# A change to a kernel

A Trainium2 kernel in raw Bass. Each change is traced through the code before it is run; then its result is given, and at the end why.

## The inputs

From the reference program:

~~~python
D_MODEL = 1024
BATCH = 1
SEQ = 256
DEPTH = 2
DEC_BATCH = 8
DEC_SEQ = 1
PAST_LEN = 2048
PAGE_SIZE = 128
N_EVEN = (DEPTH + 1) // 2
N_ODD = DEPTH // 2
ALPHA = (2 * DEPTH) ** 0.25
BETA = (8 * DEPTH) ** -0.25
LN_EPS = 1e-5
MIX_WIDTH = D_MODEL
A_HEADS = 4
A_DK = 128
A_DV = 128
A_WIDTH = A_HEADS * A_DV
A_CHUNK = 64
B_WIDTH = MIX_WIDTH - A_WIDTH
POOL_SIZES = (2, 4, 8, 16)
B_GROUPS = len(POOL_SIZES)
B_GW = B_WIDTH // B_GROUPS
POOL_CTX = max(POOL_SIZES) - 1
IN_A_WIDTH = 2 * A_HEADS * A_DK + 2 * A_WIDTH + B_WIDTH
C_HEADS = 16
C_KV_HEADS = 2
C_GROUP = C_HEADS // C_KV_HEADS
C_HD = 64
WINDOW = 128
C_SCALE = C_HD ** -0.5
IN_C_WIDTH = (C_HEADS + 2 * C_KV_HEADS) * C_HD
N_MEM = 256
M_HEADS = 4
M_HD = D_MODEL // M_HEADS
M_SCALE = M_HD ** -0.5
PEER_HEADS = 8
N_KEYS = 128
N_EXPERTS = N_KEYS * N_KEYS
PEER_DQ = 256
PEER_TOPK = 16
PEER_BLOCK = 128
kernel_name = 'hybrid_hgrn2_pool_swa_peer_step'
F32 = jnp.float32
~~~

The reference program's inputs, by name, type and shape:

~~~text
x_prompt: float32 [1, 256, 1024]
x_sample: float32 [8, 1, 1024]
mem_prompt: float32 [1, 256, 1024]
state_hgrn: float32 [1, 8, 4, 128, 128]
state_pool: float32 [1, 8, 15, 512]
cache_swa_k: float32 [1, 8, 128, 2, 64]
cache_swa_v: float32 [1, 8, 128, 2, 64]
cache_mem_k: float32 [2, 8, 256, 4, 256]
cache_mem_v: float32 [2, 8, 256, 4, 256]
w_in_a: float32 [1, 1024, 2560]
hgrn_gamma: float32 [2, 512]
hgrn_norm_g: float32 [1, 512]
pool_w: float32 [1, 4, 128, 128]
pool_scale: float32 [1, 512]
w_out_a: float32 [1, 1024, 1024]
w_in_c: float32 [1, 1024, 1280]
attn_sinks: float32 [1, 16]
w_out_c: float32 [1, 1024, 1024]
mem_wq: float32 [2, 1024, 1024]
mem_wkv: float32 [2, 1024, 2048]
mem_wo: float32 [2, 1024, 1024]
peer_wq: float32 [2, 1024, 2048]
peer_subkeys: float32 [2, 8, 2, 128, 128]
peer_u: float32 [2, 16384, 1024]
peer_v: float32 [2, 16384, 1024]
ln_g: float32 [2, 3, 1024]
ln_b: float32 [2, 3, 1024]
~~~

## The kernel

This version passes the check below. Parts that the changes do not touch are left out, as marked.

~~~python
from contextlib import ExitStack
import concourse.bass as bass
from concourse import mybir
F32 = mybir.dt.float32
F32R = mybir.dt.float32r
F16 = mybir.dt.float16
U32 = mybir.dt.uint32
ALU = mybir.AluOpType
ACT = mybir.ActivationFunctionType
AX = mybir.AxisListType.X
P = 128
D = 1024
DC = D // P
TP = 256
TS = 8
T = TP + TS
TX = T + 2
LAYERS = 2
# ... lines 19 to 22 left out
CHUNK = 64
LEVELS = tuple(1 << i for i in range(6))
# ... lines 25 to 28 left out
HD = 64
MH = 4
MHD = 256
NMEM = 256
PH = 8
TOPK = 16
NKEYS = 128
LOWEST = -3.0e38
SLOTS = 4
HC = DC // 2
# ... lines 39 to 46 left out
        step = Step(nc, io, top)
# ... lines 48 to 61 left out
class Step:
    def __init__(self, nc, io, top):
# ... lines 64 to 78 left out
        self.ps = top.enter_context(nc.psum_tensor("banks", [P, 8, 512], F32))
# ... lines 80 to 88 left out
        self.v_split = nc.alloc_semaphore("v_half_slab_split")
# ... lines 90 to 100 left out
        for layer in range(LAYERS):
# ... lines 102 to 126 left out
    def sem(self, name):
        s = self.nc.alloc_semaphore(name)
        self.layer_sems.append(s)
        return s
    def link(self, engine, name, instruction, wait=True):
        sem = {"vector": self.vector_done, "scalar": self.scalar_done, "gpsimd": self.gpsimd_done}[name]
        self.count[name] += 1
        instruction.then_inc(sem, 1)
        if wait:
            engine.wait_ge(sem, self.count[name])
# ... lines 137 to 139 left out
    def slot_free(self, sp, n):
# ... lines 141 to 145 left out
        else:
            sp.wait_ge(self.u_product if kind == "u" else self.v_split, 2 * (k + 1))
# ... lines 148 to 160 left out
    def open_attention(self, layer, ctx):
        self.attention_at = (self.nc.sbuf_base + 31) // 32 * 32
        self.q = self.sb(f"query_T{layer}", [P, DC, T], ctx=ctx)
        self.mem_k = self.sb(f"mem_k_T{layer}", [P, DC, NMEM], ctx=ctx)
        self.mem_v = self.sb(f"mem_v{layer}", [P, NMEM // P, D], ctx=ctx)
    def open_caches(self, layer, ctx):
        self.cache = [self.sb(f"cache_k_T{layer}", [P, TS, DC, NMEM], ctx=ctx),
                      self.sb(f"cache_v{layer}", [P, TS, NMEM // P, D], ctx=ctx)]
# ... lines 169 to 174 left out
    def load_values(self, sp, layer, b, part):
        sp.dma_start(self.cache[1][:, b], self.io["cache_v"][layer, b]).then_inc(self.values_loaded[part], 16)
# ... lines 177 to 180 left out
            def _(sp):
                sp.wait_ge(self.stored, 16 * self.stores)
# ... lines 183 to 192 stand in the diff
            else:
                act.wait_ge(step.product_done, step.product_count(n - 2))
        cs = slice(g * HC, (g + 1) * HC)
        nc.scalar.activation(step.slab_hi[:, (k + 1) % 2, cs], step.slab(n)[:, cs], ACT.Copy).then_inc(step.slab_hi_ready, 1)
def split_low(step, engine, n, halves):
    nc, k = step.nc, step.split_number[n]
    for g in halves:
        cs = slice(g * HC, (g + 1) * HC)
# ... lines 201 to 204 left out
def slabs_split(step, pool, n, halves=(0,)):
    for g in halves:
        pool.wait_ge(step.slab_lo_ready[g], step.split_number[n] + 1)
def product(step, pe, n, bank, s_part=None, operand=None, width=T, between=None, s_from=0, s_ahead=None):
    nc, k = step.nc, step.split_number[n]
    xh, xl = operand or step.operand
    wh, wl = step.slab_hi[:, (k + 1) % 2], step.ring_lo[:, n % SLOTS]
    out = step.ps[:, bank, 0:width]
    for c in range(DC):
        if c % HC == 0:
            pe.wait_ge(step.slab_lo_ready[c // HC], k + 1)
        if s_part is not None and c >= s_from:
            pe.wait_ge(s_part, c + 1 - s_from)
        if s_ahead is not None and c < s_from:
            pe.wait_ge(s_ahead, c + 1)
        nc.tensor.matmul(out, wh[:, c, :], xh[:, c, :], start=(c == 0), stop=False)
        nc.tensor.matmul(out, wh[:, c, :], xl[:, c, :], start=False, stop=False)
        last = nc.tensor.matmul(out, wl[:, c, :], xh[:, c, :], start=False, stop=(c == DC - 1))
        if c == HC - 1:
            last.then_inc(step.half_product_done, 1)
        if between is not None and c == between[0]:
            between[1]()
    last.then_inc(step.product_done, 1)
QUERY_BANKS = 6
MEAN_BANK, VAR_BANK = 6, 7
class Fold:
    def __init__(self, step, layer, which, count, room, split=0, chunks=0, operand=None, first_bank=3, mixed=(None, None)):
        self.operand, self.first_bank = operand or step.operand, first_bank
        self.mixed_written, self.ahead_split = mixed
        self.step, self.layer, self.which, self.count, self.split, self.chunks = step, layer, which, count, split, chunks
        self.base = step.used
        self.query = self.base + DC
        number_slabs(step, self.base, DC + count)
        self.tag = tag = f"{'mixer' if which == 0 else 'cross'}_{layer}"
        self.sub = layer * 3 + which
        part = lambda n, k: room[:, n * T:(n + k) * T]
        self.squares = part(0, DC).rearrange("p (c t) -> p c t", c=DC)
        self.total, self.square_sum, self.minus_mean = part(DC, 1), part(DC + 1, 1), part(DC + 2, 1)
        self.rstd_q = part(DC + 3, 1)
        self.columns = room[:, (DC + 4) * T:(DC + 4) * T + 2 * count].rearrange("p (k w) -> p k w", w=2)
        self.mixed_hi = step.sem(f"mixed_chunk_hi_ready_{tag}")
        self.mixed_lo = step.sem(f"mixed_chunk_split_{tag}")
        self.res = step.sem(f"residual_chunk_ready_{tag}")
        self.added = step.sem(f"residual_chunk_added_{tag}")
        self.scaled_hi = step.sem(f"scaled_chunk_hi_ready_{tag}")
        self.scaled_lo = step.sem(f"scaled_chunk_split_{tag}")
        self.mean = step.sem(f"mean_ready_{tag}")
        self.centred = step.sem(f"centred_chunk_ready_{tag}")
        self.squared = step.sem(f"squared_chunk_ready_{tag}")
        self.summed = step.sem(f"squares_added_{tag}")
        self.var = step.sem(f"variance_ready_{tag}")
        self.std = step.sem(f"deviation_ready_{tag}")
        self.rstd_ready = step.sem(f"reciprocal_ready_{tag}")
        self.cols = step.sem(f"query_scale_shift_columns_copied_{tag}")
        self.read = step.sem(f"query_chunk_read_{tag}")
        self.corrected = step.sem(f"query_chunk_corrected_{tag}")
        self.shifted = step.sem(f"query_chunk_shifted_{tag}")
# ... lines 262 to 267 left out
    def tensor(self, pe, late=None):
        step, nc = self.step, self.step.nc
        mean, var = step.ps[:, MEAN_BANK, 0:T], step.ps[:, VAR_BANK, 0:T]
# ... lines 271 to 276 left out
        for j in range(DC):
            if j >= 3:
                pe.wait_ge(self.res, j - 2)
            product(step, pe, self.base + j, j % 3, self.mixed_lo if j == 0 and self.chunks < DC else None, self.operand,
                    between=late if j == 0 else None, s_from=self.chunks, s_ahead=self.ahead_split if j == 0 else None)
# ... lines 282 to 294 left out
    def scalar(self, act, result, scale, after, before_last=None):
        step, nc = self.step, self.step.nc
# ... lines 297 to 319 left out
        def shift(k):
# ... lines 321 to 351 left out
    def vector(self, dve, result, scale, after, ready=None):
        step, nc = self.step, self.step.nc
# ... lines 354 to 415 left out
        step, nc = self.step, self.step.nc
# ... lines 417 to 431 left out
def attention_to_peer_query(step, layer, block):
    nc, io, ps = step.nc, step.io, step.ps
    L = f"_{layer}"
# ... lines 435 to 441 left out
    step.big = at("expert_activations", [P, NKEYS, T], 0)
# ... lines 443 to 455 left out
    nothing = lambda n: None
# ... lines 457 to 461 left out
    with ExitStack() as c1:
        room = step.squares[:].rearrange("p c t -> p (c t)")[:, 0:2 * D]
# ... lines 464 to 696 left out
        def _(dve):
# ... lines 698 to 723 left out
            nc.vector.tensor_reduce(ssm[:, 0:1], ps[:, 6, 0:NMEM], AX, ALU.max, negate=True).then_inc(s_sm, 1)
# ... lines 725 to 753 left out
class MemoryProducts:
    def __init__(self, step, layer, base, mem, bank):
        self.step, self.base, self.mem, self.bank_of = step, base, mem, bank
        self.values_T = None
        self.read = step.sem(f"memory_chunk_copied{layer}")
        self.copied = step.sem(f"memory_value_chunk_copied{layer}")
        self.turned = step.sem(f"memory_value_chunk_transposed{layer}")
    def bank(self, k):
        return self.step.ps[:, self.bank_of + k % 2, :]
# ... lines 763 to 769 stand in the diff
        nc = self.step.nc
        pe.wait_ge(self.copied, k - DC + 1)
        for m in range(NMEM // P):
            last = nc.tensor.transpose(self.bank(k)[:, NMEM + m * P:NMEM + (m + 1) * P],
                                       self.values_T[:, k % 2, m * P:(m + 1) * P], self.step.ident)
        last.then_inc(self.turned, 1)
    def copy(self, act, k):
        step, nc = self.step, self.step.nc
        act.wait_ge(step.product_done, step.product_count(self.base + k))
        if k < DC:
            nc.scalar.activation(step.mem_k[:, k, :], self.bank(k)[:, 0:NMEM], ACT.Copy).then_inc(self.read, 1)
        else:
            nc.scalar.activation(self.values_T[:, k % 2, :], self.bank(k)[:, 0:NMEM], ACT.Copy).then_inc(self.copied, 1)
    def copy_transposed(self, act, k):
        if k < DC:
            return
        step, nc = self.step, self.step.nc
        act.wait_ge(self.turned, k - DC + 1)
        out = step.mem_v[:, :, (k - DC) * P:(k - DC + 1) * P]
        nc.scalar.activation(out, self.bank(k)[:, NMEM:2 * NMEM].rearrange("p (m f) -> p m f", m=NMEM // P),
                             ACT.Copy).then_inc(self.read, 1)
def hgrn_pool_mixer(step, layer):
    nc, io, ps = step.nc, step.io, step.ps
    H4 = HEADS_A
    NP, NS = H4 * TP, H4 * TS
    base = step.used
    with ExitStack() as ctx:
# ... lines 797 to 816 left out
        mem, mem_lo = step.pair("memory_T", [P, DC, NMEM], "memory_lo", [P, DC, NMEM], ctx)
# ... lines 818 to 823 left out
        NB = 3
# ... lines 825 to 841 left out
        def difference(dve, i):
            if i >= NB:
                dve.wait_ge(s_pd, 2 + i - NB + 1)
            half = LEVELS[i]
# ... lines 846 to 867 left out
        memory = MemoryProducts(step, layer, base + 20, (mem_hi, mem_lo), 4)
        memory.values_T = values_T
        with ExitStack() as c1, nc.Block("mixer_in", no_gpsimd_drain=True) as block:
# ... lines 871 to 1000 left out
            def _(dve):
# ... lines 1002 to 1016 left out
                def level_mask(i):
                    half = (LEVELS + (CHUNK,))[i]
                    halves = lambda ap: ap.rearrange("p (n two t) -> p n two t", two=2, t=half)
# ... lines 1020 to 1023 left out
                def decays(n):
# ... lines 1025 to 1030 left out
                    elif n <= H4:
                        cols = slice((n - 1) * TP, n * TP)
# ... lines 1033 to 1069 left out
        base = step.used
        with ExitStack() as c1, nc.Block("mixer_attention", no_gpsimd_drain=True) as block:
            NL = len(LEVELS)
            att, part = lf[:, 0:NP], out_h[:, 0:NP]
# ... lines 1074 to 1076 left out
            sums = sb("sample_window_sums", [P, H4, TS], c1)
# ... lines 1078 to 1126 left out
            def _(sp):
                for k in range(2 * DC):
# ... lines 1129 to 1133 left out
                    if k < DC:
                        sp.wait_ge(memory.read, k + 1)
# ... lines 1136 to 1142 left out
                sp.wait_ge(memory.read, 2 * DC)
                step.store(sp, io["mem_v_out"][layer], step.mem_v[:])
            @block.tensor
# ... lines 1146 to 1152 stand in the diff
                    if k:
                        pe.wait_ge(s_kv, k)
# ... lines 1155 to 1247 left out
                memory_pair(15)
                memory.transpose(pe, 2 * DC - 1)
# ... lines 1250 to 1258 stand in the diff
                                         scale=psc[:, g:g + 1]).then_inc(s_pc, 1)
                act.wait_ge(s_rT, 1)
# ... lines 1261 to 1303 left out
            def _(pool):
# ... lines 1305 to 1325 left out
                for g in range(H4):
                    low(7 + g, (0, 1))
                    shift = 1 << g
# ... lines 1329 to 1345 left out
            def _(dve):
                link = lambda ins, wait=True: step.link(dve, "vector", ins, wait)
                def masked(n, bank, mask):
# ... lines 1349 to 1355 left out
                    half = CHUNK if n == 1 else LEVELS[n - 2]
# ... lines 1357 to 1434 left out
def window_mixer(step, layer, block):
    nc, io, ps = step.nc, step.io, step.ps
    base = step.used
    with ExitStack() as ctx:
# ... lines 1439 to 1447 left out
        mem, mem_lo = step.pair("memory_T1", [P, DC, NMEM], "memory_lo1", [P, DC, NMEM], ctx)
# ... lines 1449 to 1458 left out
        with ExitStack():
# ... lines 1460 to 1489 left out
            def _(act):
                for j in range(12):
# ... lines 1492 to 1497 left out
                    if j < 8:
                        bank = ps[:, j % 4 if j else TokenNorm.FIRST_BANK, 0:T]
                        ins = nc.scalar.activation(step.q[:, j, :], bank, ACT.Copy, scale=HD ** -0.5)
                    elif j < 10:
                        ins = nc.scalar.activation(kT[:, j - 8, :], ps[:, j % 4, 0:T], ACT.Copy)
                    else:
                        ins = nc.scalar.activation(v_T[:, j - 10, :], ps[:, j % 4, 0:T], ACT.Copy)
                    ins.then_inc(s_cp, 1)
        step.used += 12
        base = step.used
        with ExitStack() as c1:
            NB = 3
# ... lines 1510 to 1538 left out
            s_xc = step.sem("window_mixed_chunk_hi_ready")
            s_xs = step.sem("window_mixed_chunk_split")
            step.mixed_split = (s_oc, s_xs)
            between = ps[:, 5, 0:P]
            xh, xl = step.operand
            memory = MemoryProducts(step, layer, base, (mem_hi, mem_lo), 6)
# ... lines 1545 to 1586 left out
            def _(pe):
# ... lines 1588 to 1621 left out
                def sample(h):
                    if h in SAMPLE_AT:
                        pe.wait_ge(s_oc, h - 2)
                    if h == SAMPLE_AT[0]:
# ... lines 1626 to 1628 left out
                        each_pair(own_q, kx, between).then_inc(s_ss, 1)
                    elif h == SAMPLE_AT[1]:
                        pe.wait_ge(s_sp, 1)
                        nc.tensor.transpose(between, ss[:], step.ident).then_inc(s_spt, 1)
                    elif h == SAMPLE_AT[2]:
                        pe.wait_ge(s_spc, 1)
                        pe.wait_ge(s_vrow, 16)
                        each_pair(own_p, vx, between).then_inc(s_so, 1)
                    elif h == SAMPLE_AT[3]:
                        pe.wait_ge(s_sor, 1)
                        nc.tensor.transpose(between, rows_o[:], step.ident).then_inc(s_soT, 1)
# ... lines 1640 to 1646 left out
                        last = nc.tensor.transpose(ps[0:b - a, 4 + kv, t * P:(t + 1) * P], v_T[:, kv, a:b], step.ident)
                    last.then_inc(s_vT, 1)
                pe.wait_ge(s_ml, 4)
# ... lines 1650 to 1657 stand in the diff
                    if h in SAMPLE_AT:
                        pe.wait_ge((s_se, s_spc, s_sor, s_sx)[SAMPLE_AT.index(h)], 1)
                    if h:
                        values(h - 1)
                memory.transpose(pe, 2 * DC - 1)
                values(HEADS_C - 1)
            @block.vector
            def _(dve):
                link = lambda ins, wait=True: step.link(dve, "vector", ins, wait)
                dve.wait_ge(late, 32)
                link(nc.vector.tensor_scalar(nsnk[:], snk[:], -1.0, None, ALU.mult))
                def head_scores(h):
# ... lines 1670 to 1673 left out
                    nc.vector.tensor_tensor(sc[:, b, :], ps[:, h % 2, 0:3 * P], step.masks, ALU.add).then_inc(s_mk, 1)
# ... lines 1675 to 1729 left out
            def _(act):
# ... lines 1731 to 1744 left out
                def sample(h):
# ... lines 1746 to 1749 left out
                    elif h == SAMPLE_AT[1]:
# ... lines 1751 to 1753 left out
                        nc.scalar.activation(own, between.rearrange("p (a w r) -> p a w r", w=4, r=8), ACT.Copy).then_inc(s_spc, 1)
                    elif h == SAMPLE_AT[2]:
                        act.wait_ge(s_so, 1)
                        nc.scalar.activation(rows_o[:], between, ACT.Copy).then_inc(s_sor, 1)
                def chunk_high(c):
                    act.wait_ge(s_sx, 1)
                    act.wait_ge(s_oc, 2 * c + 2)
                    nc.scalar.activation(xh[:, c, :], step.mixed[:, c, :], ACT.Copy).then_inc(s_xc, 1)
                for h in range(HEADS_C):
# ... lines 1763 to 1767 left out
                                                 ACT.Copy).then_inc(s_vc, 1)
                            nc.scalar.activation(vs[:, kv, :], ps[0:TS, 4 + kv, TP:TP + P], ACT.Copy).then_inc(s_vc, 1)
# ... lines 1770 to 1779 stand in the diff
                    elif h == HEADS_C - 1:
                        for c in range(CHUNKS_AHEAD // 2, CHUNKS_AHEAD):
                            chunk_high(c)
                memory.copy_transposed(act, 2 * DC - 1)
# ... lines 1784 to 1786 left out
def peer(step, layer, block, query):
    nc, io, ps = step.nc, step.io, step.ps
    L = f"_{layer}"
    with ExitStack() as ctx:
# ... lines 1791 to 1797 left out
        ahead += (nc.alloc_sbuf_tensor_at("u_hi" + L, [P, 4, HC, P], F32R, offset=address),
# ... lines 1799 to 1804 left out
        over, step.layer_sems = step.layer_sems, []
        peer_down(step, layer, block, big, rows, gates, ahead, read, gated, over)
PLAIN = 48
GROUP = 4
# ... lines 1809 to 1817 left out
def peer_up(step, layer, block, big, qT, scratch, query_part, row_index, row_gate, ahead):
    nc, io, ps = step.nc, step.io, step.ps
    L = f"_{layer}"
    base = step.used
# ... lines 1822 to 1833 left out
    NB = 3
# ... lines 1835 to 1838 left out
    with ExitStack() as c1:
# ... lines 1840 to 1850 left out
        cols = late[:, 0:NB * GROUP * P // 2].bitcast(F16).rearrange("p (b k n) -> p b k n", b=NB, k=GROUP)
# ... lines 1852 to 1886 left out
        def _(pool):
            def split(i, s, first=False):
                for g in range(2):
                    pool.wait_ge(s_hi, 2 * (SLOTS * i + s) + g + 1)
                    buf = (2 * s + g) % 4
                    part = first_hi if first and s < 2 else hi
# ... lines 1893 to 1902 left out
        def _(pe):
# ... lines 1904 to 1924 left out
            def up(i, s, first, late=None):
# ... lines 1926 to 1934 left out
                part = first_hi if first and s < 2 else hi
# ... lines 1936 to 2051 left out
        def _(dve):
# ... lines 2053 to 2060 left out
            part = take(PH * TOPK, U32).rearrange("p (h n) -> p h n", h=PH)
# ... lines 2062 to 2181 left out
            for n in range(PLAIN, NKEYS):
# ... lines 2183 to 2193 left out
                if n == NKEYS - 2:
                    dve.wait_ge(s_wh, 1)
                    nc.vector.tensor_tensor(wl[:], big[:, 0, 0:TP], wh[:].bitcast(F32), ALU.subtract)
                    for g in range(2):
                        dve.wait_ge(s_vh, g + 1)
                        nc.vector.tensor_tensor(first_v_lo[:, chunks_of(g), :], step.slab(v_slot)[:, chunks_of(g), :],
                                                hi[:, g].bitcast(F32), ALU.subtract).then_inc(step.v_split, 1)
    step.used += NKEYS
    return s_g, s_wm
# ... lines 2203 to 2216 stand in the diff
    assert not in_pair(n)
    return n - sum(in_pair(m) for m in range(n))
def buffer_of(k):
    return k % 2 if k < WHOLE_FROM else (2 - (k - WHOLE_FROM)) % 3
# ... lines 2221 to 2227 left out
def peer_down(step, layer, block, big, row_index, row_gate, ahead, s_read, s_gated, over):
    nc, io, ps = step.nc, step.io, step.ps
    L = f"_{layer}"
    base = step.used
    vb = step.slabs[base][1]
    HALF = D // 2
    NG = TOPK // 2
    NB = 4
    room = step.squares[:].rearrange("p c t -> p (c t)")
    dense = room[:, 0:NKEYS * TS]
    own = room[:, 1536:1536 + NG * 32].rearrange("p (j n) -> p j n", n=32)
    hidden = room[:, 1808:1808 + NG]
    token_of = room[:, 1816:1816 + TS]
    group_of = room[:, 1824:1824 + TS]
    small = lambda t: (room[:, 2048 + 20 * t:2060 + 20 * t], room[:, 2060 + 20 * t:2062 + 20 * t],
                       room[:, 2062 + 20 * t:2063 + 20 * t], room[:, 2063 + 20 * t:2064 + 20 * t])
    flat = big[:].rearrange("p n t -> p (n t)")
# ... lines 2245 to 2251 stand in the diff
        first_hi = ahead[2][:, 0:2].rearrange("p b c m -> p (b c m)")
        first_lo = ahead[3][:].rearrange("p c m -> p (c m)")
# ... lines 2254 to 2257 left out
        assert v_at + 2 * 4 * HALF * 4 <= step.operand_end
        hi, lo = (nc.alloc_sbuf_tensor_at(f"v_{name}" + L, [P, 4, HALF], F32R, offset=v_at + k * 4 * HALF * 4)
                  for k, name in enumerate(("hi", "lo")))
        third_at = step.x_at + (w_at - step.x_at) % SAME_PLACE
        assert third_at + 4 * HALF * 4 <= step.x_at + DC * T * 4
        third_hi, third_lo = (nc.alloc_sbuf_tensor_at(f"third_v_{name}" + L, [P, 2, HALF], F32R, offset=third_at + k * 2 * HALF * 4)
                              for k, name in enumerate(("hi", "lo")))
        flat2 = lambda part: part.rearrange("p b f -> p (b f)")
        v_hi_of = lambda k: third_hi[:] if buffer_of(k) == 2 else hi[:, 2 * buffer_of(k):2 * buffer_of(k) + 2, :]
        v_lo_of = lambda k: third_lo[:] if buffer_of(k) == 2 else lo[:, 2 * buffer_of(k):2 * buffer_of(k) + 2, :]
        w_hi_of = lambda k: ahead[0][:] if buffer_of(k) == 2 else wh[:, buffer_of(k), :]
        w_lo_of = lambda k: ahead[1][:] if buffer_of(k) == 2 else wl[:, buffer_of(k), :]
# ... lines 2270 to 2297 left out
        s_wl = step.sem("w_lo_ready" + L)
# ... lines 2299 to 2305 left out
        s_gate = step.sem("decoded_hidden_gated" + L)
        s_own = step.sem("own_columns_ready" + L)
# ... lines 2308 to 2313 stand in the diff
        s_var = step.sem("decoded_variance_ready" + L)
        def token_round(r):
# ... lines 2316 to 2319 left out
        def _(sp):
            def refill(n):
                k = single(n)
                sp.wait_ge(step.v_split, 2 * (vb + k + 1 - SLOTS))
                sp.dma_start(step.ring[:, k % SLOTS, :], io["v"][layer * P + n]).then_inc(step.slab_ready[k % SLOTS], 16)
            def pair_load(pair):
# ... lines 2326 to 2329 left out
                else:
                    sp.wait_ge(s_wl, PASSED - 1)
# ... lines 2332 to 2347 left out
        def _(pool):
            pool.wait_ge(step.v_split, 2 * vb + 2)
# ... lines 2350 to 2372 left out
        def _(act):
            def high(n):
                step.wait_slab(act, base + n)
                for g in range(2):
                    if n >= 2:
                        act.wait_ge(s_y, 2 * n + g - 3)
                    if g:
                        nc.scalar.activation(w_hi_of(n), big[:, n, 0:TP], ACT.Copy).then_inc(s_wh, 1)
                    nc.scalar.activation(v_hi_of(n)[:, g, :], step.ring[:, n % SLOTS, g * HALF:(g + 1) * HALF],
                                         ACT.Copy).then_inc(s_hi, 1)
            def whole_high(n):
# ... lines 2384 to 2387 left out
                nc.scalar.activation(flat2(v_hi_of(k)), step.ring[:, k % SLOTS, :], ACT.Copy).then_inc(s_hi, 2)
                nc.scalar.activation(w_hi_of(k), big[:, n, 0:TP], ACT.Copy).then_inc(s_wh, 1)
# ... lines 2390 to 2396 left out
            def first_half_high(pair):
                act.wait_ge(s_pl[0], 16 * (pair + 1))
                used(pair, 1)
                nc.scalar.activation(pair_hi[:, 4, :], pair_v[:, 0, 0:HALF], ACT.Copy).then_inc(s_pvh, 1)
# ... lines 2401 to 2414 left out
            for n in range(1, MIXED_FROM):
                if n < WHOLE_FROM:
# ... lines 2417 to 2424 left out
                if n == SUM_FROM:
                    act.wait_ge(s_val, NG // NB)
# ... lines 2427 to 2433 stand in the diff
                        nc.scalar.activation(z[t][:, g * HALF:(g + 1) * HALF], ps[0:b - a, 5, :], ACT.Copy,
                                             scale=ALPHA).then_inc(s_xc, 1)
                if n == DECODED_STD_AT:
                    act.wait_ge(s_var, 1)
                    stats, mv, std, shift = small(2)
                    nc.scalar.activation(std[0:TS], mv[0:TS, 1:2], ACT.Sqrt, bias=step.eps[0:TS]).then_inc(s_std, 1)
            act.wait_ge(s_ys, 1)
            act.wait_ge(s_wl, PASSED - 1)
# ... lines 2442 to 2460 left out
        def _(dve):
            def w_low(n):
                k = single(n)
                dve.wait_ge(s_wh, k)
                nc.vector.tensor_tensor(w_lo_of(k), big[:, n, 0:TP], w_hi_of(k).bitcast(F32), ALU.subtract).then_inc(s_wl, 1)
            def low(n):
                for g in range(2):
# ... lines 2468 to 2470 left out
                    nc.vector.tensor_tensor(v_lo_of(n)[:, g, :], step.ring[:, n % SLOTS, g * HALF:(g + 1) * HALF],
                                            v_hi_of(n)[:, g, :].bitcast(F32), ALU.subtract).then_inc(step.v_split, 1)
            def whole_low(n):
# ... lines 2474 to 2476 left out
                nc.vector.tensor_tensor(flat2(v_lo_of(k)), step.ring[:, k % SLOTS, :], flat2(v_hi_of(k)).bitcast(F32),
                                        ALU.subtract).then_inc(step.v_split, 2)
# ... lines 2479 to 2481 left out
            def sums_of_two(pair):
# ... lines 2483 to 2485 left out
                halves = pair_v[:].rearrange("p s (g f) -> p (s g) f", g=2)
                nc.vector.tensor_tensor(pair_sum[:, 0:2, :], halves[:, 0:4:3, :], halves[:, 1:2, :].to_broadcast([P, 2, HALF]),
                                        ALU.add).then_inc(s_t13, 1)
            def w_sums(pair):
# ... lines 2490 to 2495 left out
                nc.vector.tensor_tensor(ws[:, 5, :], a11, ws[:, 4, :], ALU.add).then_inc(s_ws, 1)
                dve.wait_ge(s_ws, 4 * pair + 3)
                nc.vector.tensor_tensor(ws[:, 6, :], a12, ws[:, 5, :], ALU.subtract).then_inc(s_ws, 1)
            def sums_of_more(pair):
                dve.wait_ge(s_t13, pair + 1)
                used(pair, 6)
                nc.vector.tensor_tensor(pair_sum[:, 2, :], pair_sum[:, 1, :], pair_v[:, 0, 0:HALF], ALU.add).then_inc(s_t2, 1)
                dve.wait_ge(s_t2, pair + 1)
                used(pair, PER_PAIR)
                nc.vector.tensor_tensor(pair_sum[:, 3, :], pair_sum[:, 2, :], pair_v[:, 1, 0:HALF], ALU.add).then_inc(s_t4, 1)
# ... lines 2506 to 2513 left out
            for n in range(1, MIXED_FROM):
                if n < WHOLE_FROM:
# ... lines 2516 to 2522 left out
                if n == OWN_AT:
                    dve.wait_ge(s_hid, 16 * NG)
                    dve.wait_ge(s_tab, 1)
                    nc.vector.tensor_tensor(hidden, hidden, row_gate[:], ALU.mult).then_inc(s_gate, 1)
                    dve.wait_ge(s_gate, 1)
# ... lines 2528 to 2544 stand in the diff
                    nc.vector.tensor_scalar(z[2], z[2], mv[:, 0:1], std, ALU.subtract, ALU.mult).then_inc(norm.decoded, 1)
            two, more = slice(0, 2), slice(2, 4)
            for pair in range(PAIRS):
                n, m = MIXED_FROM + CYCLE * pair, PAIRS_FROM + CYCLE * pair
                whole_low(n)
                pair_v_low(pair, slice(4, 5), pair_v[:, 0, 0:HALF], 1)
# ... lines 2551 to 2554 left out
                pair_v_low(pair, slice(5, 7), pair_v[:, 1, :], 2)
                whole_low(n + 3)
                w_sums(pair)
                pair_w_low(pair, slice(0, 1), big[:, m, 0:P], 1)
                pair_w_low(pair, slice(1, 3), big[:, m + 1, 0:TP], 2)
                pair_v_low(pair, more, flat2(pair_sum[:, more, :]), 4)
                pair_v_low(pair, two, flat2(pair_sum[:, two, :]), 3)
                pair_w_low(pair, slice(3, PER_PAIR), flat2(ws[:, 3:PER_PAIR, :]), 3)
            def join():
# ... lines 2564 to 2566 left out
                def add(out, a, b, op, after=0):
# ... lines 2568 to 2590 left out
        def _(pe):
            def down(n):
                k, first = single(n), n == 0
                if not first:
                    pe.wait_ge(s_wl, k)
                for g in range(2):
                    pe.wait_ge(step.v_split, 2 * (vb + k) + g + 1)
                    if first:
                        pe.wait_ge(s_read, NKEYS - 1 + g)
                        pe.wait_ge(s_gated, NKEYS - 1 + g - FIRST_GATED)
                        half = slice(g * HALF, (g + 1) * HALF)
# ... lines 2602 to 2604 left out
                    for t in range(2):
                        bank, ts = ps[:, 2 * t + g, :], slice(t * P, (t + 1) * P)
# ... lines 2607 to 2610 left out
            def down_pair(pair):
                w_split = {"a11": 1, "a12": 2, "a22": 2, "s1": 3, "s2": 3, "s3": 3, "s4": 3}
                v_split = {"b11": 1, "b21": 2, "b22": 2, "t1": 4, "t3": 4, "t2": 3, "t4": 3}
                for w, v, k in PAIR_PRODUCTS:
                    pe.wait_ge(s_pwl, 3 * pair + w_split[w])
                    pe.wait_ge(s_pvl, 4 * pair + v_split[v])
# ... lines 2617 to 2630 left out
            def add_groups():
                pe.wait_ge(s_part, 2)
                for g in range(2):
                    last = nc.tensor.matmul(ps[0:TS, (4, 6)[g], :], group_of, got[:, 0, g * HALF:(g + 1) * HALF],
                                            start=True, stop=True)
                last.then_inc(s_ys, 1)
            def token_transposes(r):
                t, g, a, b = token_round(r)
                if r:
                    pe.wait_ge(s_xc, r)
                for k in range(HC):
                    last = nc.tensor.transpose(ps[0:b - a, 5, k * P:(k + 1) * P], step.x[:, g * HC + k, a:b], step.ident)
                last.then_inc(s_xt, 1)
            for n in range(PAIRS_FROM):
                down(n)
                if n in VALUES_AT:
                    values(VALUES_AT.index(n))
                if n == SUM_FROM + 1:
# ... lines 2649 to 2682 stand in the diff
        self.halves = [slice(g * HALF, (g + 1) * HALF) for g in range(2)]
# ... lines 2684 to 2690 stand in the diff
        self.std = step.sem("token_deviation_ready" + L)
        self.shift = step.sem("token_shift_ready" + L)
        self.normed_a = step.sem("token_half_normed_scalar" + L)
        self.normed_v = step.sem("token_half_normed_vector" + L)
        self.turned = step.sem("normed_chunk_transposed" + L)
        self.xv = step.sem("x_chunk_ready_vector" + L)
        self.xa = step.sem("x_chunk_ready_scalar" + L)
        self.hi_a = step.sem("x_chunk_hi_ready_scalar" + L)
        self.hi_v = step.sem("x_chunk_hi_ready_vector" + L)
        self.lo_p = step.sem("x_chunk_lo_ready_gpsimd" + L)
        self.lo_v = step.sem("x_chunk_lo_ready_vector" + L)
# ... lines 2702 to 2707 left out
    def sync(self, sp):
        step = self.step
        if self.next_slab is None:
# ... lines 2711 to 2713 left out
                step.store(sp, step.io["y"][:, 2 * c:2 * c + 2, :], step.x[:, 2 * c:2 * c + 2, :])
    def vector(self, dve):
# ... lines 2716 to 2743 stand in the diff
                                ALU.mult).then_inc(self.normed_v, 1)
        def low(c):
# ... lines 2746 to 2748 left out
        for c in range(DC // 2):
            j = 2 * c + 1
            dve.wait_ge(self.turned, j + 1)
            nc.vector.tensor_scalar(step.x[:, j, :], self.bank(j), self.g(j), self.b(j), ALU.mult, ALU.add).then_inc(self.xv, 1)
            if self.next_slab is not None:
# ... lines 2754 to 2757 left out
        if self.next_slab is not None:
            low(DC // 2 - 1)
    def tensor(self, pe):
        step, nc, z = self.step, self.step.nc, self.z
# ... lines 2762 to 2769 left out
        low_half, high_half = range(HC), range(HC, DC)
        pe.wait_ge(self.decoded, 1)
        decoded(low_half)
        for r in range(KEEP_BUSY):
# ... lines 2774 to 2780 stand in the diff
        pe.wait_ge(self.normed_v, 1)
        turn(1, low_half)
        pe.wait_ge(self.normed_a, 3)
        turn(1, high_half)
        if self.next_slab is None:
            return
        n = self.next_slab
# ... lines 2788 to 2802 left out
    def scalar(self, act):
        step, nc, z = self.step, self.step.nc, self.z
        xh, xl = step.operand
        def deviation(t):
            stats, mv, std, shift = self.small(t)
            act.wait_ge(self.var, t + 1)
            nc.scalar.activation(std, mv[:, 1:2], ACT.Sqrt, bias=step.eps).then_inc(self.std, 1)
        def normed(t, halves):
            stats, mv, std, shift = self.small(t)
            act.wait_ge(self.shift, t + 1)
            for g in halves:
                half = z[t][:, self.halves[g]]
                nc.scalar.activation(half, half, ACT.Identity, scale=std, bias=shift).then_inc(self.normed_a, 1)
# ... lines 2816 to 2831 left out
        step, nc = self.step, self.step.nc
# ... lines 2833 to 2875 left out
def kernel(**inputs):
# ... lines 2877 to 2899 left out
    part = [w[:, i * 512:(i + 1) * 512] for i in (0, 1, 3, 2, 4)]
    first = (part, [wc[:, :nq]] + dup)
    outs = (a["w_out_a"][0], a["w_out_c"][0])
    cols = []
    for layer in range(LAYERS):
# ... lines 2905 to 2922 left out
    io = {k: nc.dram_tensor(f"in_{k}", v.shape, F32, kind="ExternalInput").ap() for k, v in arrays.items()}
    for k, shape in _OUTS.items():
        io[k] = nc.dram_tensor(f"out_{k}", shape, F32, kind="ExternalOutput").ap()
# ... lines 2926 to 2943 left out
~~~

## The check

Each version is built for the chip and then run in the instruction-level simulator with its race detector on. The run must end, and the outputs must be finite and agree with the reference within bounds. A version can fail by a data race, a semaphore race, a deadlock, NaN or inf, wrong values, a read of memory that it has not written, or a refusal by the build. The simulator fills memory that was never written with NaN and refuses most reads of bytes that still belong to an earlier tile.

## Change 1, to the kernel above

~~~diff
--- before.py
+++ after.py
@@ -183,10 +183,10 @@
 def number_slabs(step, first, count):
     for n in range(first, first + count):
         step.split_number.setdefault(n, len(step.split_number))
-def split_high(step, act, n):
+def split_high(step, act, n, halves=range(2)):
     nc, k = step.nc, step.split_number[n]
     step.wait_slab(act, n)
-    for g in range(2):
+    for g in halves:
         if n - 2 in step.split_number:
             if g == 0:
                 act.wait_ge(step.half_product_done, step.split_number[n - 2] + 1)
@@ -763,7 +763,8 @@
     def product(self, pe, k):
         if k >= 2:
             pe.wait_ge(self.read, k - 1)
-        product(self.step, pe, self.base + k, self.bank_of + k % 2, None, self.mem, NMEM)
+        product(self.step, pe, self.base + k, self.bank_of + k % 2, None, self.mem, NMEM,
+                between=(HC, lambda: self.transpose(pe, k - 1)))
     def transpose(self, pe, k):
         if k < DC:
             return
@@ -1146,7 +1147,6 @@
             def _(pe):
                 def memory_pair(k):
                     memory.product(pe, k)
-                    memory.transpose(pe, k - 1)
                 def outer(k):
                     pe.wait_ge(s_row, 1)
                     pe.wait_ge(s_dg, k // 4 + 1)
@@ -1250,9 +1250,10 @@
             @block.scalar
             def _(act):
                 def high_and_copy(k):
-                    split_high(step, act, base + k + 2)
+                    split_high(step, act, base + k + 2, (0,))
+                    memory.copy_transposed(act, k - 1)
                     memory.copy(act, k)
-                    memory.copy_transposed(act, k - 1)
+                    split_high(step, act, base + k + 2, (1,))
                 def pool_copy(g):
                     act.wait_ge(s_py, g + 1)
                     nc.scalar.activation(step.mixed[:, H4 + g, :], ps[:, 6, 0:T], ACT.Copy,
@@ -1650,8 +1651,6 @@
                 for h in range(HEADS_C):
                     sample(h)
                     memory.product(pe, h)
-                    if h:
-                        memory.transpose(pe, h - 1)
                     if h + 2 < HEADS_C:
                         scores(h + 2)
                     transposes(h)
@@ -1770,10 +1769,11 @@
                     if h:
                         head_copy(h - 1)
                     sample(h)
-                    split_high(step, act, base + h + 2)
-                    memory.copy(act, h)
+                    split_high(step, act, base + h + 2, (0,))
                     if h:
                         memory.copy_transposed(act, h - 1)
+                    memory.copy(act, h)
+                    split_high(step, act, base + h + 2, (1,))
                     if h == HEADS_C - 2:
                         for c in range(CHUNKS_AHEAD // 2):
                             chunk_high(c)
@@ -2203,14 +2203,14 @@
 FIRST_GATED = next(n for n in range(NKEYS) if groups_before(n))
 SAME_PLACE = 512
 OWN_AT, VALUES_AT, SUM_FROM = 10, (12, 18), 22
-DECODED_STD_AT, DECODED_NORM_AT = 30, 31
+DECODED_ADD_AT, DECODED_STATS_AT, DECODED_STD_AT, DECODED_NORM_AT = 29, 31, 34, 35
 CYCLE = 6
 PAIRS_FROM, PAIRS_END = 40, 124
 PAIRS = (PAIRS_END - PAIRS_FROM) // CYCLE
 SINGLES = NKEYS - 2 * PAIRS
 MIXED_FROM = PAIRS_FROM - CYCLE + 2
 JOINED_AT = PAIRS_END - CYCLE + 4
-WHOLE_FROM = 27
+WHOLE_FROM = 28
 def in_pair(n):
     return PAIRS_FROM <= n < PAIRS_END and (n - PAIRS_FROM) % CYCLE < 2
 def single(n):
@@ -2245,7 +2245,8 @@
     z = [flat[:, 0:D], flat[:, D:2 * D], flat[0:TS, 2 * D:3 * D]]
     FREED = -(-3 * D // T)
     TOKENS_AT = (13, 16, 19, 21, 23, 25)
-    norm = TokenNorm(step, layer, z, small, base + SINGLES if layer + 1 < LAYERS else None)
+    norm = TokenNorm(step, layer, z, small, base + SINGLES if layer + 1 < LAYERS else None,
+                     (room[:, 2048:2060], room[:, 2088:2112]))
     with ExitStack() as c1:
         got_at = (nc.sbuf_base + 31) // 32 * 32
         got = step.sb("gathered_rows" + L, [P, NB, D], ctx=c1)
@@ -2308,6 +2309,7 @@
         s_val = step.sem("decoded_values_added" + L)
         s_part = step.sem("decoded_parts_copied" + L)
         s_ys = step.sem("decoded_output_ready" + L)
+        s_ya = step.sem("decoded_output_added" + L)
         s_xt = step.sem("x_tokens_transposed" + L)
         s_xc = step.sem("x_tokens_copied" + L)
         s_std = step.sem("decoded_deviation_ready" + L)
@@ -2427,7 +2429,7 @@
                     for g in range(2):
                         nc.scalar.activation(got[:, 0, g * HALF:(g + 1) * HALF], ps[:, 6 + g, :], ACT.Copy).then_inc(s_part, 1)
                 for r in range(6):
-                    if n == TOKENS_AT[r] + 1:
+                    if n == TOKENS_AT[r] + 2:
                         t, g, a, b = token_round(r)
                         act.wait_ge(s_xt, r + 1)
                         act.wait_ge(s_wl, FREED - 1)
@@ -2528,17 +2530,21 @@
                     dve.wait_ge(s_zero, 1)
                     nc.vector.tensor_tensor(own[:, :, 0:TS], hidden.unsqueeze(2).to_broadcast([P, NG, TS]),
                                             token_of.unsqueeze(1).to_broadcast([P, NG, TS]), ALU.mult).then_inc(s_own, 1)
-                if n == SUM_FROM + 5:
-                    dve.wait_ge(s_xc, 6)
-                    dve.wait_ge(s_ys, 1)
-                    link = lambda ins: step.link(dve, "vector", ins)
-                    stats, mv, std, shift = (part[0:TS] for part in small(2))
-                    for g in range(2):
-                        half = z[2][:, g * HALF:(g + 1) * HALF]
-                        link(nc.vector.tensor_tensor(half, half, ps[0:TS, (4, 6)[g], :], ALU.add))
-                        last = nc.vector.bn_stats(stats[:, 6 * g:6 * g + 6], half)
-                    link(last)
-                    nc.vector.bn_aggr(mv, stats).then_inc(s_var, 1)
+                link = lambda ins: step.link(dve, "vector", ins)
+                stats, mv, std, shift = (part[0:TS] for part in small(2))
+                decoded_half = lambda g: z[2][:, g * HALF:(g + 1) * HALF]
+                for g in range(2):
+                    if n == DECODED_ADD_AT + g:
+                        dve.wait_ge(s_xc, 6)
+                        dve.wait_ge(s_ys, 1)
+                        nc.vector.tensor_tensor(decoded_half(g), decoded_half(g), ps[0:TS, (4, 6)[g], :],
+                                                ALU.add).then_inc(s_ya, 1)
+                    if n == DECODED_STATS_AT + g:
+                        dve.wait_ge(s_ya, g + 1)
+                        last = nc.vector.bn_stats(stats[:, 6 * g:6 * g + 6], decoded_half(g))
+                        if g:
+                            link(last)
+                            nc.vector.bn_aggr(mv, stats).then_inc(s_var, 1)
                 if n == DECODED_NORM_AT:
                     dve.wait_ge(s_std, 1)
                     link(nc.vector.reciprocal(std, std))
@@ -2649,34 +2655,36 @@
                     add_groups()
                 if n in TOKENS_AT:
                     token_transposes(TOKENS_AT.index(n))
-            pe.wait_ge(s_var, 1)
+            pe.wait_ge(s_ya, 2)
             for pair in range(PAIRS):
                 down_pair(pair)
                 for j in range(2, CYCLE):
                     down(PAIRS_FROM + CYCLE * pair + j)
             for n in range(PAIRS_END, NKEYS - 2):
                 down(n)
-            for t in range(2):
+            for t, g, cols in norm.LAST_PIECES:
                 for n in (NKEYS - 2, NKEYS - 1):
                     k = single(n)
-                    if t == 0:
+                    if t == 0 and g == 0:
                         pe.wait_ge(s_wl, k)
                         pe.wait_ge(step.v_split, 2 * (vb + k + 1))
-                    for g in range(2):
-                        bank, ts = ps[:, 2 * t + g, :], slice(t * P, (t + 1) * P)
-                        nc.tensor.matmul(bank, w_hi_of(k)[:, ts], v_hi_of(k)[:, g, :], start=False, stop=False)
-                        nc.tensor.matmul(bank, w_lo_of(k)[:, ts], v_hi_of(k)[:, g, :], start=False, stop=False)
-                        last = nc.tensor.matmul(bank, w_hi_of(k)[:, ts], v_lo_of(k)[:, g, :], start=False,
-                                                stop=(n == NKEYS - 1))
-                        if n == NKEYS - 1:
-                            last.then_inc(norm.tile_done, 1)
+                    bank, ts = ps[:, 2 * t + g, cols], slice(t * P, (t + 1) * P)
+                    nc.tensor.matmul(bank, w_hi_of(k)[:, ts], v_hi_of(k)[:, g, cols], start=False, stop=False)
+                    nc.tensor.matmul(bank, w_lo_of(k)[:, ts], v_hi_of(k)[:, g, cols], start=False, stop=False)
+                    last = nc.tensor.matmul(bank, w_hi_of(k)[:, ts], v_lo_of(k)[:, g, cols], start=False,
+                                            stop=(n == NKEYS - 1 and cols.stop == HALF))
+                last.then_inc(norm.piece_done, 1)
             norm.tensor(pe)
     step.used += SINGLES
 KEEP_BUSY = 14
 TOKEN_TILES = ((0, P), (P, TP), (TP, T))
 class TokenNorm:
     FIRST_BANK = 4
-    def __init__(self, step, layer, z, small, next_slab):
+    LAST_PIECES = ((0, 0, slice(0, 512)), (0, 1, slice(0, 512)), (1, 0, slice(0, 512)), (1, 1, slice(0, 256)),
+                   (1, 1, slice(256, 512)))
+    STATS_WIDTH = (512, 256)
+    def __init__(self, step, layer, z, small, next_slab, piece_stats):
+        self.piece_stats = piece_stats
         self.step, self.layer, self.z, self.small, self.next_slab = step, layer, z, small, next_slab
         self.sub = layer * 3 + 2
         HALF = D // 2
@@ -2684,7 +2692,7 @@
         L = f"_{layer}"
         if next_slab is not None:
             number_slabs(step, next_slab, 2)
-        self.tile_done = step.sem("down_tile_half_ready" + L)
+        self.piece_done = step.sem("down_piece_ready" + L)
         self.decoded = step.sem("decoded_output_normed" + L)
         self.sums = step.sem("residual_half_ready" + L)
         self.var = step.sem("token_variance_ready" + L)
@@ -2716,28 +2724,39 @@
         step, nc, z = self.step, self.step.nc, self.z
         xh, xl = step.operand
         link = lambda ins: step.link(dve, "vector", ins)
-        def residual(t):
-            for g in range(2):
-                dve.wait_ge(self.tile_done, 2 * t + g + 1)
-                half = z[t][:, self.halves[g]]
-                nc.vector.tensor_tensor(half, half, step.ps[:, 2 * t + g, :], ALU.add).then_inc(self.sums, 1)
-        def moments(t):
-            stats, mv, std, shift = self.small(t)
-            for g in range(2):
-                dve.wait_ge(self.sums, 2 * t + g + 1)
-                last = nc.vector.bn_stats(stats[:, 6 * g:6 * g + 6], z[t][:, self.halves[g]])
+        HALF = D // 2
+        def residual(k):
+            t, g, cols = self.LAST_PIECES[k]
+            dve.wait_ge(self.piece_done, k + 1)
+            part = z[t][:, self.halves[g]][:, cols]
+            nc.vector.tensor_tensor(part, part, step.ps[:, 2 * t + g, cols], ALU.add).then_inc(self.sums, 1)
+        def statistics(k):
+            t, g, cols = self.LAST_PIECES[k]
+            dve.wait_ge(self.sums, k + 1)
+            width = self.STATS_WIDTH[t]
+            for a in range(HALF * g + cols.start, HALF * g + cols.stop, width):
+                j = a // width
+                last = nc.vector.bn_stats(self.piece_stats[t][:, 6 * j:6 * j + 6], z[t][:, a:a + width])
+            return last
+        def moments(t, last):
             link(last)
-            nc.vector.bn_aggr(mv, stats).then_inc(self.var, 1)
+            nc.vector.bn_aggr(self.small(t)[1], self.piece_stats[t]).then_inc(self.var, 1)
         def scale_and_shift(t):
             stats, mv, std, shift = self.small(t)
             dve.wait_ge(self.std, t + 1)
             link(nc.vector.reciprocal(std, std))
             nc.vector.tensor_scalar(shift, mv[:, 0:1], std, -1.0, ALU.mult, ALU.mult).then_inc(self.shift, 1)
         residual(0)
-        moments(0)
+        statistics(0)
         residual(1)
+        moments(0, statistics(1))
+        residual(2)
+        statistics(2)
         scale_and_shift(0)
-        moments(1)
+        residual(3)
+        statistics(3)
+        residual(4)
+        moments(1, statistics(4))
         scale_and_shift(1)
         stats, mv, std, shift = self.small(1)
         nc.vector.tensor_scalar(z[1][:, self.halves[0]], z[1][:, self.halves[0]], mv[:, 0:1], std, ALU.subtract,
@@ -2774,7 +2793,7 @@
             nc.tensor.transpose(step.ps[:, self.FIRST_BANK, 512 - P:512], step.ident, step.ident)
         pe.wait_ge(self.normed_a, 1)
         turn(0, low_half)
-        pe.wait_ge(self.sums, 4)
+        pe.wait_ge(self.sums, len(self.LAST_PIECES))
         decoded(high_half)
         pe.wait_ge(self.normed_a, 2)
         turn(0, high_half)
~~~

### Trace

1. The hunks, in order.
- `split_high` takes `halves`.
- `MemoryProducts.product` issues `transpose(k - 1)` after chunk `c == HC` of product k; the two separate PE calls go.
- Both ScalarE loops become high half 0, `copy_transposed(k - 1)`, `copy(k)`, high half 1; semaphores `read`, `copied`, `turned`, `slab_hi_ready`; banks 4/5 and 6/7.
- `DECODED_*` become 29, 31, 34, 35; `WHOLE_FROM` 28, which moves `buffer_of`.
- `TokenNorm` gets `piece_stats` in `room`; new semaphore `s_ya`.
- Token copies move to `TOKENS_AT[r] + 2`; bank 5, `s_xt`, `s_xc`.
- The decoded add and statistics spread over n = 29 to 32; PE waits `s_ya >= 2`.
- The last matmuls run in five pieces; bank 3 splits into columns 0:256 and 256:512; `tile_done` becomes `piece_done`; the `sums` wait becomes 5.

2. Transposes inside the product. Does `transpose(k - 1)` disturb product k? Product k writes bank `bank_of + k % 2`, the transpose the other one: k = 9 in the window mixer writes bank 7 and transposes into bank 6, columns 256:512. The accumulation bits of bank 7 stay untouched. For k = 0 to 8, k - 1 < DC returns at once, k - 1 = -1 included. The transpose waits `copied >= k - DC`, so the ScalarE read of that bank's columns 0:256 is complete.

3. Can the new order deadlock? For k = 9 PE mid-product needs `copied >= 1`, from `copy(8)`, which waits only for product 8. ScalarE trip 9: half 0 of slab 11 waits `half_product_done` of slab 9 (c = 3), `copy_transposed(8)` waits `turned >= 1` (after c = 4), `copy(9)` waits product 9. Chunk c = 4 needs `slab_lo_ready[1]` of slab 9, whose high half 1 was issued at the end of trip 7. No cycle among the printed lines; the places of `low` on GpSimd are left out.

4. Order of `read` increments. They run copy(0..7), giving 1 to 8, then `copy_transposed(8..15)`, giving 9 to 16, in the old order and the new. Product 10 waits `read >= 9`, the copy out of bank `bank_of + 0` for k = 8; product 15 waits 14, the copy for k = 13. `values_T[:, k % 2]` is rewritten by `copy(k)` after product k, which follows `transpose(k - 2)` on PE. `slab_hi_ready` still counts half 0 then half 1 per slab. Closed.

5. `WHOLE_FROM = 28`. `buffer_of`: 26 gives 0, 27 gives 1, 28 gives 2, 29 gives 1, 30 gives 0, 31 gives 2. Slab 29 reuses the buffer of 27, as 28 reused that of 26 before; the waits in `whole_high` are left out. Buffer 2 lies over `step.x`, whose last reader is `token_transposes(5)` at n = 25. ScalarE waits `s_xt >= 6` at n = 25 + 2 = 27, one trip before it writes buffer 2 at n = 28. That wait orders the overwrite.

6. Token copies two trips late: copies at n = 15, 18, 21, 23, 25, 27. PE at n = 21 waits `s_xc >= 3`, given at ScalarE n = 21, whose `high(21)` waits `s_y >= 39 + g`, from `down(19)`. At n = 25 PE waits `s_xc >= 5`, given at ScalarE n = 25, needing `down(23)` and round 4's transposes at n = 23. All lie behind PE's position. Bank 5 stays ordered by `s_xt` and `s_xc`.

7. Decoded path. n = 29 adds bank 4 into `z[2]` half 0 after `s_xc >= 6` and `s_ys >= 1`; n = 30 adds bank 6. `bn_stats` at 31 and 32 waits `s_ya` 1 and 2; `link(last)` precedes `bn_aggr`. ScalarE takes `s_var` at 34, VectorE `s_std` at 35, both under `MIXED_FROM = 40 - 6 + 2 = 36`. PE's `s_ya >= 2` follows both PSUM reads, which suffices before banks 4 and 6 are reused.

8. `piece_stats`. `small(0)` spans 2048 to 2064, `small(1)` 2068 to 2084, `small(2)` 2088 to 2104. Tile 0 uses 2048:2060 with j = 0, 1. Tile 1 uses 2088:2112, which is 24 columns for j = 0 to 3: piece 2 writes j = 0, 1, piece 3 j = 2, piece 4 j = 3. `room` has 8 × 264 = 2112 columns, so it fits exactly. It overlays `small(2)`, last read by VectorE at n = 35 and by ScalarE before `s_std`; many waited VectorE instructions lie between. Every column is written before `bn_aggr`.

9. The five pieces on PE. `last.then_inc(norm.piece_done, 1)` gives 1 after bank 0, 2 after bank 1, 3 after bank 2, 4 after `ps[:, 3, 0:256]`, 5 after `ps[:, 3, 256:512]`. Each piece has six matmuls. After the increment to 4, PE goes straight into piece 4: the only waits in the loop stand under `if t == 0 and g == 0`. All use `start=False`, so no bits are cleared and the sums are right.

10. Does VectorE read bank 3 while PE writes it? `residual(3)` waits `piece_done >= 4` and reads `step.ps[:, 3, 0:256]` on all 128 partitions. At that moment PE has six matmuls into `ps[:, 3, 256:512]` to run, with no wait on `sums`; its next waits are in `norm.tensor`, and `sums >= 5` comes only later. VectorE has no wait for 5 before `residual(4)`. The preceding `scale_and_shift(0)` waits `std >= 1`, which comes from tile 0 through ScalarE and depends on `piece_done >= 2` only. So nothing orders the read against the writes. The Trainium skill, PSUM — Partial Sum Buffer, states that two engines on one bank and quadrant collide even on disjoint columns, and that the guard must go by bank, not by address. The old code incremented once per whole bank, after its last write. Here the bank is shared between a PE write and a VectorE read.

11. Remaining counts. `sums` reaches 5 after `residual(4)`; `decoded(high_half)` waits for 5, so the banks are free. `var`, `std` and `shift` still count two each. `bn_stats` on 256 columns is narrower than before, and SBUF use does not grow.

12. Weighing. Steps 2 to 8 close on printed waits, apart from the unseen waits of `whole_high` and `low`. Step 10 is a missing order in the program itself, present on every schedule: the read of bank 3 columns 0:256 in `residual(3)` against piece 4's matmuls into columns 256:512. The bytes are disjoint, so the values may be right and detection rests on the conflict being tracked per bank. The forecast is a PSUM bank conflict at the end of `peer_down` in layer 0.

Verdict before the run: it fails with a data race (chance of passing: 24 in 100).

### Result

The version failed with a data race.

~~~text
PsumBankConflict: PSUM bank conflict (core 0): DVE READ(banks) and the earlier PE WRITE(banks) both use PSUM bank 3, partitions 0-31, and nothing orders them: the earlier instruction is PE instruction #7387 and engine DVE is only synchronized with PE instructions through #7381.
Prior Instruction I-14897 :  PE Matmult out=[dt.float32@banks_set+1792:[[4096, 128], [1, 256]]] in=[dt.float32r@v_lo_0_10782_set+768:[[2048, 128], [1, 256]], dt.float32r@w_hi_0_set+128:[[512, 128], [1, 128]]] start_tensor_calc=False stop_tensor_calc=True tile_size=(128, 128) tile_position=(0, 0)  update:S[down_piece_ready_0]++1
Current Instruction I-12802 : DVE TensorTensor wait:S[down_piece_ready_0]>=4 out=[dt.float32@expert_activations_0_2295_set+1536:[[33792, 128], [1, 256]]] in=[dt.float32@expert_activations_0_2295_set+1536:[[33792, 128], [1, 256]], dt.float32@banks_set+1536:[[4096, 128], [1, 256]]] op=AluOpType.add  update:S[residual_half_ready_0]++1
~~~

## Trying a fix

Step 10 found this: VectorE, past `piece_done >= 4`, reads bank 3 from `banks+1536`, while PE instruction #7387 still writes `banks+1792`; VectorE is synchronized only through #7381, piece 3's last matmul. The repair tried here makes the wait in `residual` cover every piece of its bank.

~~~diff
--- before.py
+++ after.py
@@ -2728,5 +2728,5 @@
         def residual(k):
             t, g, cols = self.LAST_PIECES[k]
-            dve.wait_ge(self.piece_done, k + 1)
+            dve.wait_ge(self.piece_done, sum(piece[:2] <= (t, g) for piece in self.LAST_PIECES))
             part = z[t][:, self.halves[g]][:, cols]
             nc.vector.tensor_tensor(part, part, step.ps[:, 2 * t + g, cols], ALU.add).then_inc(self.sums, 1)
~~~

The sum gives 1, 2, 3, 5, 5, so `residual(3)` starts only after the matmul that carries the fifth increment, the last write to bank 3. PE gives that increment without waiting for `sums`, so no cycle arises, and `sums` still reaches 5. What remains is a hidden fault: the `stop` flag missing on columns 0:256, `piece_stats` over `small(2)`, or the window mixer of layer 1, not seen to finish. Chance of passing: 81 in 100.

The patched version passed the check.

The pass confirms that bank 3 is read after its last write and that the check finds no second fault: the missing `stop` flag on columns 0:256, the placement of `piece_stats` and the window mixer of layer 1 all passed in the simulator; the patched version was not run on a chip. The patch cures the fault. It gives up the overlap of `residual(3)` with the fifth piece; making bank 3 one piece in `LAST_PIECES`, with the calls `residual(4)` and `statistics(4)` adapted to four pieces, would be another place to mend.

## Why change 1 failed

The rule comes from the Trainium skill, PSUM — Partial Sum Buffer: two engines on one bank and quadrant collide even at disjoint columns, so the guard goes by bank. The earlier kernel read bank 3 only after `tile_done` reached 4, behind its last write. A chip would be harmed too where the accesses overlap in time: that page reports `PSUM_COLLISION`, status 1004, and wrong read data.

The trace in hindsight. The forecast before the first run was right, by the real cause. Step 10 decided it, on the counts of step 9. Step 5 is false in one clause: under `WHOLE_FROM = 27`, `buffer_of` gave 1, 0, 2, 1 for 25 to 28, so slab 28 reused the buffer of 25, not that of 26. Under 27 every slab split whole from 28 on reused a buffer from three slabs before, so the whole slab 29 reusing 27's buffer, two slabs apart, has no such precedent; it did not cause this failure. The message settles the doubt in step 12: the conflict is tracked per bank, and it names a partition range. Step 3 rested on left-out lines for the GpSimd `low` calls, step 5 for the `whole_high` waits, step 8 for the shape of `step.squares`, and step 10 for the start of `norm.tensor`. The patched version keeps the transposes, `WHOLE_FROM = 28`, the later token copies, `s_ya` and `piece_stats`, so its pass bears out in the simulator what steps 2 to 4, 6 and 7 conclude, the buffer order of step 5 and the layout of step 8.

To carry over. When a change splits the matmuls into one PSUM bank into column pieces and signals after each piece, check whether the released reader touches the bank while TensorE still writes its other columns in the same 32-partition quadrants. Each write to that bank and quadrant must be ordered against the read: either the reader waits for it, as here, or TensorE holds it back until the read is done.
